# A change to a kernel

A Trainium2 kernel in raw Bass. Each change is traced through the code before it is run; then its result is given, and at the end why.

## The inputs

From the reference program:

~~~python
D_MODEL = 2048
BATCH = 1
SEQ = 256
DEPTH = 2
DEC_BATCH = 8
DEC_SEQ = 4
PAST_LEN = 2048
PAGE_SIZE = 128
N_MIXERS = 2
HEAD_SIZE = 64
N_HEADS = D_MODEL // HEAD_SIZE
DECAY_LORA = max(32, int(round(D_MODEL ** 0.5 * 1.8 / 32)) * 32)
AAA_LORA = max(32, int(round(D_MODEL ** 0.5 * 1.8 / 32)) * 32)
MV_LORA = max(32, int(round(D_MODEL ** 0.5 * 1.3 / 32)) * 32)
GATE_LORA = max(32, int(round(D_MODEL ** 0.8 * 0.6 / 32)) * 32)
GN_EPS = 64e-5
LN_EPS = 1e-5
POOL_WINDOWS = (2, 4, 8, 16)
POOL_GROUPS = len(POOL_WINDOWS)
POOL_GROUP_WIDTH = D_MODEL // POOL_GROUPS
POOL_BUF = max(POOL_WINDOWS) - 1
D_FF = int(math.ceil(8 * D_MODEL / 3 / 256)) * 256
ALPHA = (2 * DEPTH) ** 0.25
BETA = (8 * DEPTH) ** -0.25
N_RWKV = (DEPTH + N_MIXERS - 1) // N_MIXERS
N_POOL = DEPTH // N_MIXERS
kernel_name = "rwkv7_pool_interleaved_deepnorm_step"
_drawn_inputs = setup_inputs
def setup_inputs(seed: int = 0) -> dict:
    key = jax.random.key(seed)
    ks = iter(jax.random.split(key, 40))
    nrm = lambda shape, s: jax.random.normal(next(ks), shape, jnp.float32) * s
    D, H, N = D_MODEL, N_HEADS, HEAD_SIZE
    G, W = POOL_GROUPS, POOL_GROUP_WIDTH
    nv = max(N_RWKV - 1, 1)
    return {
        "x_prompt": nrm((BATCH, SEQ, D), 1.0),
        "x_sample": nrm((DEC_BATCH, DEC_SEQ, D), 1.0),
        "state_wkv": nrm((N_RWKV, DEC_BATCH, H, N, N), 0.3),
        "state_shift": nrm((N_RWKV, DEC_BATCH, D), 1.0),
        "state_pool": nrm((N_POOL, DEC_BATCH, POOL_BUF, D), 1.0),
        "ln_g": 1.0 + nrm((DEPTH, 2, D), 0.05),
        "ln_b": nrm((DEPTH, 2, D), 0.02),
        "rw_mu": jax.random.uniform(next(ks), (N_RWKV, 6, D), jnp.float32),
        "rw_wr": nrm((N_RWKV, D, D), D ** -0.5),
        "rw_wk": nrm((N_RWKV, D, D), D ** -0.5),
        "rw_wv": nrm((N_RWKV, D, D), D ** -0.5),
        "rw_wo": nrm((N_RWKV, D, D), D ** -0.5 * BETA),
        "rw_w0": jax.random.uniform(next(ks), (N_RWKV, D), jnp.float32, -3.0, 1.0),
        "rw_w1": nrm((N_RWKV, D, DECAY_LORA), D ** -0.5),
        "rw_w2": nrm((N_RWKV, DECAY_LORA, D), 0.1 * DECAY_LORA ** -0.5),
        "rw_a0": nrm((N_RWKV, D), 0.1),
        "rw_a1": nrm((N_RWKV, D, AAA_LORA), D ** -0.5),
        "rw_a2": nrm((N_RWKV, AAA_LORA, D), 0.3 * AAA_LORA ** -0.5),
        "rw_v0": nrm((nv, D), 0.1),
        "rw_v1": nrm((nv, D, MV_LORA), D ** -0.5),
        "rw_v2": nrm((nv, MV_LORA, D), 0.3 * MV_LORA ** -0.5),
        "rw_g1": nrm((N_RWKV, D, GATE_LORA), D ** -0.5),
        "rw_g2": nrm((N_RWKV, GATE_LORA, D), GATE_LORA ** -0.5),
        "rw_kk": 0.85 + nrm((N_RWKV, D), 0.05),
        "rw_ka": 1.0 + nrm((N_RWKV, D), 0.05),
        "rw_rk": nrm((N_RWKV, H, N), 0.1),
        "rw_gn_g": 1.0 + nrm((N_RWKV, D), 0.05),
        "rw_gn_b": nrm((N_RWKV, D), 0.02),
        "pool_w": nrm((N_POOL, G, W, W), W ** -0.5 * BETA),
        "pool_scale": 1.0 + nrm((N_POOL, D), 0.1),
        "ffn_w_in": nrm((DEPTH, D, 2 * D_FF), D ** -0.5),
        "ffn_w_down": nrm((DEPTH, D_FF, D), D_FF ** -0.5 * BETA),
    }
def setup_inputs(seed=0):
    import zlib
    import numpy as np
    out = dict(_drawn_inputs(seed))
    spreads = {}
    factors = {'rw_w1': 5.821, 'rw_w2': 5.273, 'rw_kk': 12.206, 'rw_gn_g': 5.953, 'rw_gn_b': 21.806}
    for name, (base, spread) in spreads.items():
        noise = np.random.default_rng([zlib.crc32(name.encode()), seed]).standard_normal(out[name].shape)
        drawn = base * np.exp(spread * noise) if base else spread * noise
        out[name] = jnp.asarray(drawn.astype(out[name].dtype))
    for name, factor in factors.items():
        out[name] = (out[name] * factor).astype(out[name].dtype)
    return out
~~~

## The kernel

This version passes the check below. Parts that the changes do not touch are left out, as marked.

~~~python
from contextlib import ExitStack
import numpy as np
import concourse.bass as bass
from concourse import mybir
F32 = mybir.dt.float32
F32R = mybir.dt.float32r
ACT = mybir.ActivationFunctionType
ALU = mybir.AluOpType
D = 2048
SEQ = 256
NSEQ, NSTEP = 8, 4
NS = NSEQ * NSTEP
T = SEQ + NS
HN = 64
H = D // HN
FF = 5632
P = 128
# ... lines 18 to 28 left out
CH = 64
SLAB = dict(first=4, ffn0=24, pool=176, ffn1=180)
OUT = dict(first=0, o=20, ffn0=36, pool=156, ffn1=172)
FFN_SLABS, FFN_OUTS = 76, 60
# ... lines 33 to 45 left out
MU_ROW = dict(r=0, w=1, k=2, v=3, a=4, g=5)
PCOL = dict(w0=96, a0=112, k_k=128, k_a=144, r_k=160, gn_g=176, gn_b=192, scale=208, ln_g=256, ln_b=320)
def shape_constants():
    i = np.arange(P)[:, None]
    j = np.arange(P)[None, :]
    same = (i // CH) == (j // CH)
    cols = [np.eye(P), np.full((P, P), 1.0 / D), same, same / HN]
    perm = np.concatenate([c.astype(np.float32) for c in cols], 1)
    def level(n, m):
        a, b = np.arange(n)[:, None], np.arange(n)[None, :]
        return (a // (2 * m) == b // (2 * m)) & (a // m % 2 == 1) & (b // m % 2 == 0)
    t4 = np.arange(NS)
    s4 = (t4[:, None] // NSTEP) == (t4[None, :] // NSTEP)
    up, upi = t4[:, None] < t4[None, :], t4[:, None] <= t4[None, :]
    notstart = np.ones(T)
    notstart[0:SEQ:CH] = 0
# ... lines 62 to 72 stand in the diff
        w = 2 << g
        inv[g] = w / np.minimum(w, np.arange(16) + 1).astype(np.float32)
    sel = np.zeros((P, 4, NSEQ, NSTEP), np.float32)
    for g in range(4):
        for b in range(NSEQ):
            for t in range(NSTEP):
                for u in range(max(0, 16 + t - (2 << g)), BUF):
# ... lines 80 to 86 stand in the diff
    def turn(self, i):
        assert self.per == 0 or self.n in (0, self.per), self.n
# ... lines 89 to 93 left out
def build(nc, x_prompt, x_sample, state_wkv, state_shift, state_pool, ln_g, ln_b, rw_mu, rw_wr, rw_wk, rw_wv,
# ... lines 95 to 98 left out
    with ctx:
        base = (nc.sbuf_base + 31) // 32 * 32
        place = {}
        def at(name, shape, dt, offset):
            n = 4
            for s in shape[1:]:
                n *= s
            place[name] = (offset, offset + n)
            return nc.alloc_sbuf_tensor_at(name, shape, dt, offset=base + offset)
# ... lines 108 to 117 left out
        OMU = at("OMU", [P, 96], F32, after("PAR"))
        CP = at("CP", [P, 4 * P], F32, after("OMU"))
# ... lines 120 to 128 left out
        R = at("R", [P, KC, T], F32, after("ML1"))
# ... lines 130 to 146 left out
        MIXV = at("MIXV", [P, KC, T], F32, place["ML0"][0])
# ... lines 148 to 151 left out
        def ring(name, shape, dt=F32):
            t = at(name, shape, dt, off[0])
            off[0] = (place[name][1] + 31) // 32 * 32
            assert off[0] <= place["PAR"][0], (name, off[0])
# ... lines 156 to 185 stand in the diff
        hid = place["MH1"][0]
        HH = at("HH", [P, HG, T], F32R, hid)
        HL = at("HL", [P, HG, T], F32R, after("HH"))
        assert after("HL") <= after("XX")
# ... lines 190 to 208 left out
        IDN = CP[:, 0:P]
        AVG = CP[:, P:2 * P]
        HEADS = CP[:, 2 * P:3 * P]
        HEADAVG = CP[:, 3 * P:4 * P]
        cm = [0]
# ... lines 214 to 230 stand in the diff
        D0, D1 = PS[6], PS[7]
        def one(t, c):
            return t[:, bass.ds(c, 1), :].rearrange("p a t -> p (a t)")
        def chunk(z, i):
            return 2 * i + z.b
        def par(name, c):
            return PAR[:, bass.ds(PCOL[name] + c, 1)]
# ... lines 238 to 279 left out
        hid_self = sem("hid_self")
        stores = sem("stores")
# ... lines 282 to 294 stand in the diff
            def __init__(self, name, steps, b):
                assert len(set(steps)) == len(steps)
                self.sem, self.steps, self.n, self.at = sem(f"{name}_pair{b}"), steps, len(steps), 0
            def done(self, ins, step):
                assert self.steps[self.at % self.n] == step, (step, self.steps[self.at % self.n])
                self.at += 1
                ins.then_inc(self.sem, 1)
# ... lines 302 to 304 left out
        for b, z in enumerate(pairs):
# ... lines 306 to 308 left out
            z.s0in, z.stored, z.store_done = sem(f"s0in{b}"), sem(f"stored{b}"), sem(f"store_done{b}")
# ... lines 310 to 384 left out
        def _(sp):
# ... lines 386 to 466 left out
            for q in range(4):
                cs = slice(q * 512, (q + 1) * 512)
# ... lines 469 to 477 left out
        def _(pool):
# ... lines 479 to 499 left out
            for col, n, src in prow:
                pool.dma_start(PROW[col % P:col % P + n, col // P, :], src).then_inc(prow_in, 16)
            pool.dma_start(shift_p[0], x_prompt[0, SEQ - 1:SEQ, :]).then_inc(stores, 16)
            pool.dma_start(shift_s[0], x_sample[:, NSTEP - 1, :]).then_inc(stores, 16)
            pool.dma_start(pool_s[0][:, 0:BUF - NSTEP, :], state_pool[0][:, NSTEP:BUF, :]).then_inc(stores, 16)
# ... lines 505 to 511 left out
            def results(z, i, more):
# ... lines 513 to 515 left out
                for b2 in range(2):
                    for h in range(2):
                        dst = wkv_s[0].rearrange("(b c) h v k -> c v b h k", c=2)[b2]
                        dst = dst[:, :, bass.ds(4 * i + 2 * z.b + h, 1), :]
                        pool.dma_start(dst.rearrange("v b h k -> v b (h k)"),
                                       z.SOS[b2 * HN:(b2 + 1) * HN, :, h * HN:(h + 1) * HN]).then_inc(z.stored, 16)
                pool.wait_ge(z.stored, 80 * i + 64)
                if more:
                    states(z, i + 1)
# ... lines 525 to 532 stand in the diff
            states(pairs[0], 0)
            pool.wait_ge(xkept, 16)
            pool.wait_ge(mixlo_ready, MIXED)
            states(pairs[1], 0)
# ... lines 537 to 575 left out
        def _(pe):
# ... lines 577 to 616 left out
            for n in range(2, len(FIRST)):
                take_slab(SLAB["first"] + n)
                take_bank(n)
                for k in range(KC):
                    if k % 4 == 0:
                        pe.wait_ge(mixlo_ready, MIX[FIRST[n].rstrip("0123456789")] * KC + k + 4)
                    ins = first(n, k)
                    if FIRST[n] in LAST_USE and k in (3, 7, 11):
# ... lines 625 to 634 stand in the diff
                    value = pe.to_reg(value)
                    pe.wait_ge(const_in, 16)
                pe.wait_ge(steps.sem, value)
            def pair(z, p, i, part, done):
                PA, PB, PC = z.B
                blocks = [(t, h, r) for t in range(2) for h in range(2) for r in range(2)]
# ... lines 641 to 650 left out
                if part == DENSE:
                    def ready(steps, step, turn=0):
                        await_step(steps, step, i, turn)
# ... lines 654 to 698 left out
                def blockwise(bank, col, lhs, rhs):
                    for t, h, r in blocks:
                        u = 2 * t + h
# ... lines 702 to 707 stand in the diff
                    await_step(z.dve, "yout", i, -1)
                    for b in range(4):
                        ins = pe.transpose(PA[:, b * P:(b + 1) * P], z.S0N[:, b, :], IDN)
                    z.pe.done(ins, "s0")
# ... lines 712 to 715 left out
                    await_step(z.nact, "var", i, -1)
# ... lines 717 to 777 stand in the diff
                            for h in range(2):
                                ins = pe.matmul(PA[hr[h], 320 + b * 8:320 + (b + 1) * 8], z.S0T[hr[h], b, :], z.WR[hr[h], b, :],
                                                start=True, stop=True)
                    if lv == 3:
                        await_step(z.dve, "uvx", i)
# ... lines 783 to 785 left out
                    if lv == 4:
                        await_step(z.dve, "snw2", i)
                        for b in range(4):
# ... lines 789 to 817 stand in the diff
                    return
                await_step(z.act, "mv", i)
                await_step(z.dve, "t4", i)
                for t, h, r in blocks:
# ... lines 822 to 827 stand in the diff
                await_step(z.act, "q", i)
                col = lambda t, r: slice(t * P + r * CH, t * P + (r + 1) * CH)
                def state(c):
                    t, rr = c // 2, hr[c % 2]
                    for h in range(2):
                        pe.matmul(PC[hr[h], 384:384 + HN], z.TOK[rr, t, 1, hr[h]], z.U[rr, t, hr[h]],
                                  start=True, stop=False)
                        ins = pe.matmul(PC[hr[h], 384:384 + HN], z.TOK[rr, t, 2, hr[h]], z.TOK[rr, t, 3, hr[h]],
# ... lines 836 to 844 stand in the diff
                    await_step(z.dve, f"st{c - 1}", i)
                    for h in range(2):
# ... lines 847 to 872 stand in the diff
            weave("D" * PHASES[DENSE], pair, (0, 0, DENSE))
            pe.wait_ge(wkv_const, 16)
            def units():
                bank = [D0, D1]
                n = 0
                def take_output(n):
                    if n < 2:
                        pe.wait_ge(pairs[1].dact.sem, pairs[1].dact.value("v", KC // 2 - 1))
                    else:
                        pe.wait_ge(*evicted(n - 2))
                for e, (kind, m, a) in enumerate(UNITS):
                    pe.wait_ge(pc_lo, 3 + ALL + e + 1)
                    slot = e % SLOTS
                    if kind == "gate":
                        for c in range(2):
                            take_output(n)
                            for k in range(2):
                                cs = slice((2 * k + c) * P, (2 * k + c + 1) * P)
# ... lines 891 to 1055 left out
        def _(act):
# ... lines 1057 to 1119 left out
            def flat(t):
                return t.rearrange("p a b -> p (a b)")
# ... lines 1122 to 1138 left out
            def pair(z, p, i, part, done):
                PA, PB, PC = z.B
                def await_step(steps, step, turn=0):
                    act.wait_ge(steps.sem, steps.value(step, i, turn))
# ... lines 1143 to 1154 left out
                if part == DENSE:
                    slots = {0: 2, 1: 3, 2: 4, 3: 5, 4: 6, 6: 7, 7: 8, 8: 9, 9: 10}
                    for ph in range(PHASES[DENSE]):
# ... lines 1158 to 1174 left out
                        if ph == 10:
                            act.wait_ge(pc_used, p * PIECES + 12)
                            await_step(z.dve, "bonv", -1)
# ... lines 1178 to 1192 left out
                if part == FRONT:
                    await_step(z.dve, "csx")
# ... lines 1195 to 1200 left out
                    await_step(z.pe, "s0")
                    z.act.done(act.activation(flat(z.S0T[:, :, :]), PA[:, :], ACT.Copy), "s0t")
                    norm("var")
                    yield
# ... lines 1205 to 1227 stand in the diff
                                                  ACT.Copy), "wr")
                    if lv == 4:
                        await_step(z.pe, "x4")
                        z.act.done(act.activation(flat(z.SOS[:, :, :]), PA[:, :], ACT.Copy), "sos")
                    yield
                    if lv == 1:
                        await_step(z.pe, "t1")
                        z.act.done(act.activation(z.QT[:, :], PA[:, 224:224 + NS], ACT.Copy), "qt")
                    if lv == 4:
                        await_step(z.pe, "t4")
# ... lines 1238 to 1249 left out
                for c in range(1, 4):
                    yield
# ... lines 1252 to 1258 stand in the diff
            begun = pair(pairs[0], 0, 0, DENSE, None)
            for n in range(PHASES[DENSE]):
# ... lines 1261 to 1269 left out
            def units():
                unit_hi(2)
                n = 0
                for e in range(len(UNITS) + 1):
                    unit_hi(e + AHEAD)
                    if e:
                        kind, m, a = UNITS[e - 1]
                        if kind == "gate":
                            for c in range(2 * m, 2 * m + 2):
                                act.wait_ge(yg_ready, c + 1)
                                act.activation(MH[0][:, c, :], R[:, c, :], ACT.Copy).then_inc(ygh_ready, 1)
                        if kind == "early" and a == EARLY - 1:
                            act.wait_ge(pc_used, 3 + ALL + e)
                            act.activation(OP[:, m, :], (D0, D1)[m % 2][:, 0:T], ACT.Copy).then_inc(early_ready, 1)
# ... lines 1284 to 1291 left out
            def third_hi(s0):
                act.wait_ge(raw_landed[2], 16 * (s0 // 4 + 1))
# ... lines 1294 to 1314 left out
            def ffn(layer, n_after):
                for g in range(2):
                    s0 = SLAB[f"ffn{layer}"] + g * FFN_SLABS
                    o0 = OUT[f"ffn{layer}"] + g * FFN_OUTS
                    def up(i, last):
# ... lines 1320 to 1432 left out
        def _(dve):
# ... lines 1434 to 1510 left out
            hr = [slice(0, HN), slice(HN, P)]
# ... lines 1512 to 1527 left out
            def pair(z, p, i, part, done):
                PA, PB, PC = z.B
                def await_step(steps, step, turn=0):
                    dve.wait_ge(steps.sem, steps.value(step, i, turn))
                def link(ins, step):
                    z.dve.done(ins, step)
                    await_step(z.dve, step)
# ... lines 1535 to 1551 left out
                        z.ndve.done(dve.tensor_tensor(y, y, z.BON, ALU.add), "done")
# ... lines 1553 to 1565 left out
                if part == NORM:
# ... lines 1567 to 1571 left out
                    norm("rest")
                    yield
# ... lines 1574 to 1591 stand in the diff
                    dve.scalar_tensor_tensor(out=z.AR[:, 0, :], in0=z.KK, scalar=-1.0, in1=z.CSX[:, :], op0=ALU.mult,
# ... lines 1593 to 1619 stand in the diff
                was = PA[:, 320:384].rearrange("p (b n) -> p b n", b=NSEQ)
# ... lines 1621 to 1659 stand in the diff
                    yield
                if part == FRONT:
                    return
                await_step(z.act, "q")
                z.dve.done(dve.tensor_tensor(z.BON, PB[:, 128:128 + T], z.V, ALU.mult), "bonv")
                yield
                await_step(z.pe, "s0c")
# ... lines 1667 to 1690 left out
            def last_mix(c):
                mu = PAR[:, MU_ROW["v"] * KC + c:MU_ROW["v"] * KC + c + 1]
                to = MIXV[:, c, :]
# ... lines 1694 to 1696 left out
                dve.scalar_tensor_tensor(out=to[:, SEQ:T], in0=XPS[:, c, :], scalar=mu, in1=to[:, SEQ:T],
                                         op0=ALU.mult, op1=ALU.add).then_inc(mt_ready, 1)
# ... lines 1699 to 1705 left out
            for n in range(PHASES[DENSE]):
                for c in range(max(4 * n, 4), min(4 * n + 4, KC)):
                    if c + 1 < KC:
                        last_mix(c + 1)
# ... lines 1710 to 1715 stand in the diff
                    dve.tensor_tensor(ML[0][:, c, :], R[:, c, :], MH[0][:, c, :].bitcast(F32), ALU.subtract)\
                       .then_inc(ygl_ready, 1)
                unit_lo(2)
                for e in range(len(UNITS) + 2):
# ... lines 1720 to 1729 left out
                                dve.wait_ge(z.ndve.sem, z.ndve.value("done", c // 2))
# ... lines 1731 to 1742 left out
                    if 0 <= b < 4:
                        cs = slice(4 * b, 4 * b + 4)
# ... lines 1745 to 1747 left out
                        dve.scalar_tensor_tensor(out=X[:, cs, 1:T + 1], in0=X[:, cs, 1:T + 1], scalar=ALPHA,
                                                 in1=OP[:, cs, :], op0=ALU.mult, op1=ALU.add).then_inc(added, 1)
# ... lines 1750 to 1754 left out
                dve.wait_ge(z.ndve.sem, z.ndve.value("done", KC // 2 - 1))
# ... lines 1756 to 1768 left out
                dve.tensor_tensor(SQ[:, 8:12, :], SQ[:, 8:12, :], SQ[:, 12:16, :], ALU.add).then_inc(ln["pairs"], 1)
# ... lines 1770 to 1953 left out
                    dve.scalar_tensor_tensor(out=X[:, n, 1:T + 1], in0=PS[m][:, 0:T], scalar=par("scale", n),
                                             in1=X[:, n, 1:T + 1], op0=ALU.mult, op1=ALU.add).then_inc(out_free, 1)
# ... lines 1956 to 2003 left out
    for i, shape in enumerate(_OUTS):
# ... lines 2005 to 2008 left out
~~~

## The check

Each version is built for the chip and then run in the instruction-level simulator with its race detector on. The run must end, and the outputs must be finite and agree with the reference within bounds. A version can fail by a data race, a semaphore race, a deadlock, NaN or inf, wrong values, a read of memory that it has not written, or a refusal by the build. The simulator fills memory that was never written with NaN and refuses most reads of bytes that still belong to an earlier tile. The race detector takes semaphore waits and drains, with what follows from them, as order. Queue order serves between TensorE's matmuls and transposes, except in the row-tile case below; on another engine it does not order a compute instruction's write after an earlier compute instruction's read, whatever the distance. It also counts as data races, when nothing orders them, two engines on one PSUM bank and 32-partition quadrant, reads included; two matmuls from different row tiles of one tiling mode into one bank and quadrant; and two Pool instructions in which different Q7 cores both read or both write the same 16 partitions, the cores being counted from each operand's start partition. A wait on an engine's compute instruction covers its earlier compute instructions. Most reads of SBUF or PSUM bytes last written under another tensor's name are refused, padding included.

## Change 1, to the kernel above

~~~diff
--- before.py
+++ after.py
@@ -62,11 +62,10 @@
     notstart[SEQ::NSTEP] = 0
     half = lambda m: np.tile(m, (2, 1))
     ci, cj = np.arange(CH)[:, None], np.arange(CH)[None, :]
-    wkv = [same & (i < j), same & (i <= j), half(ci < cj)] + [half(level(CH, m)) for m in (2, 4, 8, 16, 32)]
+    wkv = [same & (i <= j), half(ci < cj)] + [half(level(CH, m)) for m in (2, 4, 8, 16, 32)]
     wkv += [half(level(CH, 1).T), half(np.eye(CH))]
-    wkv += [np.tile(s4 & up, (4, 1)), np.tile(s4 & upi, (4, 1)), np.tile(level(NS, 1).T, (4, 1)),
-            np.tile(level(NS, 2), (4, 1)), np.tile(np.eye(NS), (4, 1)),
-            np.tile(t4[:, None] // NSTEP == np.arange(NSEQ)[None, :], (4, 1)), np.tile(notstart, (P, 1))]
+    wkv += [np.tile(s4 & up, (4, 1)), np.tile(s4 & upi, (4, 1)),
+            np.tile(t4[:, None] // NSTEP == np.arange(NSEQ)[None, :], (4, 1)), np.tile(notstart, (P, 1)), half(ci >= NS)]
     wkv = np.concatenate([c.astype(np.float32) for c in wkv], 1)
     inv = np.ones((4, 16), np.float32)
     for g in range(4):
@@ -80,7 +79,7 @@
                     sel[b * BUF + u, g, b, t] = 1
     inv = np.concatenate([np.tile(inv.reshape(1, 64), (P, 1)), sel.reshape(P, 128)], 1)
     return perm, wkv, inv.astype(np.float32)
-NW = 256 + 8 * CH + 64 + 32 * 3 + 8 + T
+NW = P + 8 * CH + 64 + 8 + T + 1
 class Chain:
     def __init__(self, eng, sem, per=0):
         self.eng, self.sem, self.per, self.i, self.n = eng, sem, per, 0, 0
@@ -156,30 +155,30 @@
             return t
         CW = ring("CW", [P, NW])
         TILES = dict(
-            K=[P, T], V=[P, T], SG=[P, T], A=[P, T], KK=[P, T], RKP=[P, T], BON=[P, T],
+            UT=[P, 2 * NS], K=[P, T], V=[P, T], SG=[P, T], A=[P, T], KK=[P, T], RKP=[P, T], BON=[P, T],
             S0N=[P, 4, P], S0T=[P, NSEQ, HN],
-            AR=[P, 2, T], BF=[P, T], KF=[P, T],
+            AR=[P, 2, T], BK=[P, 2 * T],
             CS=[P, T], CSX=[P, T], PC=[P, T],
             TOK=[P, 2, 4, P], TS=[P, 3, HN],
-            RB=[P, 2, 2, P], MR=[P, 2, 2, 2 * P], LT=[P, 4, CH], SM=[P, 64],
-            TT=[P, 2, 4, CH],
-            STI=[P, NS], STT=[P, NS], SXL=[P, NS],
-            WR=[P, NSEQ, 8], QT=[P, NS], MVS=[P, HN], UT=[P, NS], YS=[P, NS],
-            ST=[P, 2, HN], SPD=[P, HN], SOP=[HN, P])
-        SHARED = dict(XL=("AR", [P, 4, CH]), MV=("KF", [P, 4, HN]), WT=("CS", [P, 2, P]), Q=("CSX", [P, 4, HN]),
-                      U=("BF", [P, 2, P]), UVX=("S0N", [P, NSEQ, HN]), SOS=("S0N", [P, 4, P]))
+            RB=[P, 2, 2, P], KA=[P, 4, CH], KR=[P, 2, 2, P], LT=[P, 5, CH],
+            TT=[P, 2, 5, CH], XL=[P, 5, CH],
+            WR=[P, NSEQ, 8], QT=[P, NS], MVS=[P, HN], YS=[P, NS],
+            ST=[P, 2, HN], SPD=[P, HN], SOP=[P, HN])
+        SHARED = dict(MV=("BK", 4 * T, [P, 4, HN]), WT=("CS", 0, [P, 2, P]), Q=("CSX", 0, [P, 4, HN]),
+                      U=("BK", 0, [P, 2, P]), UVX=("S0N", 0, [P, NSEQ, HN]), SOS=("S0N", 0, [P, 4, P]))
         class Tiles:
             pass
         pairs = []
         for b in range(2):
             z = Tiles()
             t = {n: ring(f"{n}_{b}", shape) for n, shape in TILES.items()}
-            t |= {n: at(f"{n}_{b}", shape, F32, place[f"{o}_{b}"][0]) for n, (o, shape) in SHARED.items()}
+            t |= {n: at(f"{n}_{b}", shape, F32, place[f"{o}_{b}"][0] + add) for n, (o, add, shape) in SHARED.items()}
             z.K, z.V, z.SG, z.A, z.KK, z.RKP, z.BON = [t[n][:, :] for n in ("K", "V", "SG", "A", "KK", "RKP", "BON")]
-            z.S0N, z.S0T, z.AR, z.BF, z.KF = [t[n] for n in ("S0N", "S0T", "AR", "BF", "KF")]
+            z.BF, z.KF_AT = t["BK"][:, 0:T], T + NS
+            z.S0N, z.S0T, z.AR, z.BK = [t[n] for n in ("S0N", "S0T", "AR", "BK")]
             z.CS, z.CSX, z.PC, z.TOK, z.TS = [t[n] for n in ("CS", "CSX", "PC", "TOK", "TS")]
-            z.RB, z.MR, z.LT, z.SM, z.TT, z.XL = [t[n] for n in ("RB", "MR", "LT", "SM", "TT", "XL")]
-            z.STI, z.STT, z.SXL, z.MV, z.WT, z.Q = [t[n] for n in ("STI", "STT", "SXL", "MV", "WT", "Q")]
+            z.RB, z.KA, z.KR, z.LT, z.TT, z.XL = [t[n] for n in ("RB", "KA", "KR", "LT", "TT", "XL")]
+            z.MV, z.WT, z.Q = [t[n] for n in ("MV", "WT", "Q")]
             z.WR, z.QT, z.MVS, z.UT, z.YS, z.U = [t[n] for n in ("WR", "QT", "MVS", "UT", "YS", "U")]
             z.ST, z.SPD, z.UVX, z.SOS, z.SOP = [t[n] for n in ("ST", "SPD", "UVX", "SOS", "SOP")]
             pairs.append(z)
@@ -214,17 +213,15 @@
         def cw(n):
             cm[0] += n
             return CW[:, cm[0] - n:cm[0]]
-        M_PROD = cw(256)
+        M_INCL = cw(P)
         M_CHUNK = cw(CH)
         M_LEVEL = [cw(CH) for _ in range(5)]
         M_ONE = cw(CH)
         IDC = cw(CH)
         MS_PROD = cw(64)
-        MS_ONE = cw(NS)
-        MS_TWO = cw(NS)
-        IDS = cw(NS)
         MS_SEQ = cw(NSEQ)
         NOTSTART = cw(T)
+        HIGH = cw(1)
         assert cm[0] == NW
         for b, z in enumerate(pairs):
             z.b, z.B, z.YT = b, PS[3 * b:3 * b + 3], TM[:, b, :]
@@ -282,13 +279,13 @@
         final_stores = sem("final_stores")
         levels = [f"{n}{lv}" for lv in range(5) for n in ("x", "t")]
         later = [f"{n}{c}" for c in range(1, 4) for n in ("u", "s")]
-        PE_STEPS = (["s0", "tok", "prod", "two"] + levels + ["q", "s0c"] + later + ["y"])
-        DVE_STEPS = (["cs", "csx", "kt", "kt2", "bfa", "rkp", "feats", "sm", "tit", "stt", "two", "masks"]
-                     + levels[:6] + ["utc", "uvx"] + levels[6:8] + ["snw", "snw2"] + levels[8:]
-                     + ["bonv", "st0"]
+        PE_STEPS = (["s0", "tok", "prod"] + levels + ["q", "s0c"] + later + ["y"])
+        DVE_STEPS = (["cs", "csx", "kt", "kt2", "bfa", "rkp", "feats", "sm", "tit", "ti", "turn", "masks"]
+                     + ["x0", "t0", "turn0", "x1", "t1", "turn1", "x2", "t2", "utc", "turn2", "uvx"]
+                     + ["x3", "t3", "snw", "turn3", "snw2", "x4", "t4", "bonv", "st0"]
                      + [f"{n}{c}" for c in range(1, 4) for n in ("spd", "u", "st")]
                      + ["yr", "yout"])
-        ACT_STEPS = ["decays", "s0t", "tok", "two", "wr", "qt", "sos", "mv", "q", "sop"]
+        ACT_STEPS = ["decays", "s0t", "tok", "wr", "qt", "sos", "mv", "q", "sop"]
         DENSE_STEPS = dict(pe=["w", "kn"], act=["k", "kk", "sq", "sg", "a", "root", "v"], dve=["inv", "unit"])
         NORM_STEPS = dict(pe=["mean", "var"], dve=["cen", "rstd", "norm", "scale", "done"], act=["sq", "var", "sd"])
         class Steps:
@@ -525,8 +522,8 @@
                 value = pool.to_reg(z.act.value("sop", i))
                 pool.wait_ge(const_in, 16)
                 pool.wait_ge(z.act.sem, value)
-                pool.dma_start(wkv_p[0, 0].rearrange("h v k -> v h k")[:, bass.ds(4 * i + 2 * z.b, 2), :],
-                               z.SOP[:, :].rearrange("v (h k) -> v h k", h=2)).then_inc(z.stored, 16)
+                pool.dma_start(wkv_p[0, 0][bass.ds(4 * i + 2 * z.b, 2), :, :].rearrange("h v k -> (h v) k"), z.SOP[:, :])\
+                    .then_inc(z.stored, 16)
                 pool.wait_ge(z.stored, 80 * i + 80)
                 pool.sem_inc(z.store_done, 1)
             pool.wait_ge(slab_used, 2 + SLAB["ffn0"])
@@ -625,10 +622,8 @@
                         ins.then_inc(place_free, 1)
                 ins.then_inc(slab_used, 1)
             hr = [slice(0, HN), slice(HN, P)]
-            def lo32(h):
-                return slice(h * HN, h * HN + 32)
-            def hi32(h):
-                return slice(h * HN + 32, h * HN + 64)
+            def flat(t):
+                return t.rearrange("p a b -> p (a b)")
             def await_step(steps, step, i, turn=0):
                 value = steps.value(step, i, turn)
                 if not isinstance(i, int):
@@ -702,6 +697,12 @@
                         ins = pe.matmul(bank[hr[r], col + u * CH:col + (u + 1) * CH], lhs(hr[r], u), rhs(hr[r], u),
                                         start=True, stop=True)
                     return ins
+                def per_head(bank, col, lhs, rhs):
+                    for q in hr:
+                        x = rhs(q)
+                        n = x.shape[1] * (x.shape[2] if len(x.shape) > 2 else 1)
+                        ins = pe.matmul(bank[q, col:col + n], lhs(q), x, start=True, stop=True)
+                    return ins
                 if part == FRONT:
                     norm("mean")
                     pe.wait_ge(z.s0in, 64 * i + 64)
@@ -717,61 +718,36 @@
                     await_step(z.act, "s0t", i)
                     await_step(z.dact, "v", i)
                     await_step(z.dve, "feats", i)
-                    feats = [z.AR[:, 0, :], z.BF[:, :], z.KF[:, :], z.V]
+                    feats = [z.AR[:, 0, :], z.BF[:, :], z.BK[:, z.KF_AT:2 * T], z.V]
                     for t in range(2):
                         for n, f in enumerate(feats):
                             pe.transpose((PA, PB)[t][:, n * P:(n + 1) * P], f[:, t * P:(t + 1) * P], IDN)
                     for h in range(2):
-                        for n, (f, y) in enumerate(((0, 0), (0, 1), (1, 0), (2, 1), (3, 0), (3, 1))):
-                            c = T + (n // 2) * HN
-                            ins = pe.matmul(PC[h * HN + 32 * y:h * HN + 32 * y + 32, c:c + HN],
-                                            feats[f][hr[h], SEQ:T], CP[hr[h], hr[h]], start=True, stop=True)
+                        q = hr[h]
+                        two = slice(SEQ, SEQ + 2 * NS)
+                        for n, f in enumerate((flat(z.AR[:, :, :])[q, two], z.BK[q, two], z.V[q, T - 2 * NS:T])):
+                            ins = pe.matmul(PC[q, T + n * HN:T + (n + 1) * HN], f, CP[q, q], start=True, stop=True)
                     z.pe.done(ins, "tok")
                     yield
                     await_step(z.act, "tok", i)
-                    for t in range(2):
-                        for h in range(2):
-                            ts = slice(t * P, (t + 1) * P)
-                            pe.matmul((PA, PB)[h][:, ts], z.BF[hr[h], ts], z.AR[hr[h], 1, ts], start=True, stop=True)
-                    for t in range(2):
-                        for h in range(2):
-                            for r in range(2):
-                                cs = slice(t * P + r * CH, t * P + (r + 1) * CH)
-                                pe.matmul((PA, PB)[h][hr[r], 256 + t * CH:256 + (t + 1) * CH], z.BF[hr[h], cs],
-                                          z.AR[hr[h], 0, cs], start=True, stop=True)
-                    for h in range(2):
-                        for y, f in ((0, z.BF), (1, z.KF)):
-                            pe.matmul(PA[h * HN + 32 * y:h * HN + 32 * y + 32, 384:448], f[hr[h], SEQ:T],
-                                      z.AR[hr[h], :, SEQ:T], start=True, stop=True)
-                    def key_products(bank, h):
-                        for t in range(2):
-                            ins = pe.matmul(bank[:, t * 256:(t + 1) * 256], z.KF[hr[h], t * P:(t + 1) * P],
-                                            z.AR[hr[h], :, t * P:(t + 1) * P], start=True, stop=True)
-                        return ins
-                    z.pe.done(key_products(PC, 0), "prod")
-                    yield
-                    await_step(z.dve, "two", i)
-                    blockwise(PB, 0, lambda q, u: z.TT[q, 1, u, :], lambda q, u: IDC[q, :])
-                    for h in range(2):
-                        pe.matmul(PB[lo32(h), 256:256 + NS], z.STT[lo32(h), :], IDS[lo32(h), :], start=True, stop=True)
-                    z.pe.done(key_products(PA, 1), "two")
+                    for f in range(2):
+                        for t, h, r in blocks:
+                            at, c = t * P + r * CH, f * 256 + t * P
+                            ins = pe.matmul((PA, PB)[h][hr[r], c:c + P], z.BK[hr[h], f * z.KF_AT + at:f * z.KF_AT + at + CH],
+                                            z.AR[hr[h], :, at:at + CH], start=True, stop=True)
+                        if f == 0:
+                            per_head(PC, 0, lambda q: z.BK[q, SEQ:SEQ + 2 * NS], lambda q: z.AR[q, :, SEQ:T])
+                    z.pe.done(ins, "prod")
+                    yield
                     yield
                 for lv in LEVELS[part]:
-                    if lv == 0:
-                        await_step(z.dve, "masks", i)
-                    await_step(*((z.act, "two", i) if lv == 0 else (z.dve, f"t{lv - 1}", i)))
+                    await_step(z.dve, f"turn{lv - 1}" if lv else "turn", i)
                     ins = blockwise(PC, 0, lambda q, u: z.LT[q, u, :], lambda q, u: z.TT[q, 0, u, :])
                     if lv == 0:
-                        for h in range(2):
-                            ins = pe.matmul(PA[lo32(h), 64:64 + NS], z.SM[lo32(h), 0:NS], z.STI[lo32(h), :],
-                                            start=True, stop=True)
+                        ins = per_head(PC, 256, lambda q: z.LT[q, 4, :], lambda q: z.TT[q, 0, 4, :])
                     if lv == 1:
-                        for h in range(2):
-                            pe.matmul(PA[lo32(h), 128:128 + HN], z.SM[hi32(h), 0:NS], z.TS[hi32(h), 2, :],
-                                      start=True, stop=True)
-                        for h in range(2):
-                            ins = pe.matmul(PA[hr[h], 192:192 + NS], z.TS[lo32(h), 0, :], z.STT[lo32(h), :],
-                                            start=True, stop=True)
+                        per_head(PA, 128, lambda q: z.LT[q, 4, :], lambda q: z.TS[q, 2, :])
+                        ins = per_head(PA, 192, lambda q: z.TS[q, 0, :], lambda q: z.TT[q, 1, 4, 0:NS])
                     if lv == 2:
                         await_step(z.act, "qt", i)
                         for b in range(NSEQ):
@@ -789,29 +765,19 @@
                             ins = pe.transpose(PA[:, b * P:(b + 1) * P], z.UVX[:, 2 * b:2 * b + 2, :], IDN)
                     z.pe.done(ins, f"x{lv}")
                     yield
+                    if lv == 0:
+                        await_step(z.dve, "masks", i)
                     await_step(z.dve, f"x{lv}", i)
-                    if lv < 4:
-                        ins = blockwise(PB, 0, lambda q, u: z.TT[q, 1, u, :], lambda q, u: z.XL[q, u, :])
-                    ins = blockwise(PB, 256, lambda q, u: z.XL[q, u, :], lambda q, u: z.TT[q, 1, u, :])
+                    ins = blockwise(PB, 0, lambda q, u: z.XL[q, u, :], lambda q, u: z.TT[q, 1, u, :])
                     if lv == 0:
-                        for h in range(2):
-                            ins = pe.matmul(PA[lo32(h), 96:96 + NS], z.SXL[lo32(h), :], z.STT[lo32(h), :],
-                                            start=True, stop=True)
+                        ins = per_head(PB, 256, lambda q: z.XL[q, 4, :], lambda q: z.TT[q, 1, 4, :])
                     if lv == 1:
                         await_step(z.act, "wr", i)
-                        for h in range(2):
-                            ins = pe.matmul(PA[hr[h], 224:224 + NS], z.MVS[lo32(h), :], z.STT[lo32(h), :],
-                                            start=True, stop=True)
+                        ins = per_head(PA, 224, lambda q: z.MVS[q, :], lambda q: z.TT[q, 1, 4, 0:NS])
                     if lv == 2:
-                        for h in range(2):
-                            ins = pe.matmul(PA[lo32(h), 256:256 + HN], z.UT[hr[h], :], CP[hr[h], hr[h]],
-                                            start=True, stop=True)
+                        ins = per_head(PA, 256, lambda q: z.UT[q, :], lambda q: CP[q, q])
                     if lv == 4:
-                        for t in range(2):
-                            for h in range(2):
-                                u = 2 * t + h
-                                ins = pe.matmul(PC[:, 256 + u * HN:256 + (u + 1) * HN], z.MR[:, t, h, 0:P], z.TOK[:, t, 3, hr[h]],
-                                                start=True, stop=True)
+                        ins = blockwise(PC, 256, lambda q, u: z.KA[q, u, :], lambda q, u: z.TOK[q, u // 2, 3, hr[u % 2]])
                     z.pe.done(ins, f"t{lv}")
                     yield
                 if part == FRONT:
@@ -822,6 +788,7 @@
                     pe.matmul((PB, PC)[r][hr[h], t * CH:(t + 1) * CH], z.TOK[hr[r], t, 0, hr[h]],
                               z.TT[hr[r], 1, 2 * t + h, :], start=True, stop=True)
                 blockwise(PA, 0, lambda q, u: z.TT[q, 1, u, :], lambda q, u: z.MV[q, u, :])
+                per_head(PA, 256, lambda q: z.TS[q, 2, :], lambda q: z.LT[q, 4, 32:64])
                 ins = pe.matmul(PB[:, 128:128 + T], HEADS, z.RKP, start=True, stop=True)
                 z.pe.done(ins, "q")
                 yield
@@ -836,9 +803,10 @@
                                         start=False, stop=True)
                     return ins
                 z.pe.done(state(0), "s0c")
-                for h in range(2):
-                    pe.matmul(PA[hr[h], 0:128], z.TOK[:, 0, 3, hr[h]], z.MR[:, 0, h, P:2 * P], start=True,
-                              stop=False)
+                for t in range(2):
+                    for h in range(2):
+                        pe.matmul(PA[hr[h], t * P:(t + 1) * P], z.TOK[:, t, 3, hr[h]], z.KR[:, t, h, :], start=t == 0,
+                                  stop=False)
                 yield
                 for c in range(1, 4):
                     t, rr = c // 2, hr[c % 2]
@@ -847,26 +815,20 @@
                         ins = pe.matmul((PB, PC)[h][rr, 448:512], z.WT[hr[h], t, rr], z.ST[hr[h], c % 2, :],
                                         start=True, stop=True)
                     z.pe.done(ins, f"u{c}")
-                    if c == 2:
-                        for h in range(2):
-                            pe.matmul(PA[hr[h], 128:256], z.TOK[:, 1, 3, hr[h]], z.MR[:, 1, h, P:2 * P], start=True,
-                                      stop=False)
                     for h in range(2):
                         pe.matmul(PA[hr[h], col(t, c % 2)], z.ST[hr[h], c % 2, :],
                                   z.AR[hr[h], 1, c * CH:(c + 1) * CH], start=False, stop=False)
                     yield
                     await_step(z.dve, f"u{c}", i)
                     z.pe.done(state(c), f"s{c}")
-                    if c % 2:
-                        for h in range(2):
-                            pe.matmul(PA[hr[h], t * P:(t + 1) * P], z.U[:, t, hr[h]], z.RB[:, t, h, :],
-                                      start=False, stop=True)
-                    yield
-                for h in range(2):
-                    pe.matmul(PA[hr[h], 256:256 + NS], z.TS[hr[h], 2, :], z.SM[hr[h], 32:64], start=True, stop=True)
+                    if c == 3:
+                        for t in range(2):
+                            for h in range(2):
+                                pe.matmul(PA[hr[h], t * P:(t + 1) * P], z.U[:, t, hr[h]], z.RB[:, t, h, :],
+                                          start=False, stop=t == 1)
+                    yield
                 await_step(z.dve, "st3", i)
-                ins = pe.transpose(PC[0:HN, 128:128 + P], z.ST[:, 0, :], IDN)
-                z.pe.done(ins, "y")
+                z.pe.done(per_head(PC, 128, lambda q: z.ST[q, 0, :], lambda q: CP[q, q]), "y")
                 yield
             pe.wait_ge(lhl_ready, 4)
             pe.wait_ge(out_free, 4 + len(FIRST))
@@ -1205,23 +1167,16 @@
                     await_step(z.pe, "tok")
                     for t in range(2):
                         act.activation(flat(z.TOK[:, t, :, :]), (PA, PB)[t][:, :], ACT.Copy)
-                    z.act.done(act.activation(flat(z.TS[:, :, :]), PC[:, T:T + 3 * HN], ACT.Copy), "tok")
+                    act.activation(flat(z.TS[:, 0:2, :]), PC[:, T:T + 2 * HN], ACT.Copy)
+                    z.act.done(act.activation(z.TS[:, 2, :], PC[:, T + 2 * HN:T + 3 * HN], ACT.Copy, scale=HIGH), "tok")
                     norm("sd")
                     yield
                     yield
-                    await_step(z.pe, "two")
-                    act.activation(flat(z.TT[:, 0, :, :]), PB[:, 0:256], ACT.Copy)
-                    for h in range(2):
-                        q = slice(h * HN, h * HN + 32)
-                        ins = act.activation(z.STI[q, :], PB[q, 256:256 + NS], ACT.Copy)
-                    z.act.done(ins, "two")
                     yield
                 for lv in LEVELS[part]:
                     if lv == 1:
                         await_step(z.pe, "x1")
-                        for h in range(2):
-                            q = slice(h * HN, h * HN + 32)
-                            act.activation(z.MVS[q, :], PA[q, 128:128 + HN], ACT.Copy)
+                        act.activation(z.MVS[:, :], PA[:, 128:128 + HN], ACT.Copy)
                         act.activation(z.WR[:, :, 4:8], z.AR[:, 1, SEQ:T].rearrange("p (b t) -> p b t", b=NSEQ), ACT.Copy)
                         z.act.done(act.activation(z.WR[:, :, 0:4],
                                                   PA[:, 192:192 + NS].rearrange("p (b t) -> p b t", b=NSEQ),
@@ -1252,7 +1207,7 @@
                     yield
                 await_step(z.pe, "y")
                 act.wait_ge(z.store_done, i + 1)
-                z.act.done(act.activation(z.SOP[:, :], PC[0:HN, 128:128 + P], ACT.Copy), "sop")
+                z.act.done(act.activation(z.SOP[:, :], PC[:, 128:128 + HN], ACT.Copy), "sop")
                 yield
             piece_hi(0, 0)
             piece_hi(0, 1)
@@ -1574,18 +1529,21 @@
                     return
                 def bcast(m, n):
                     return m.unsqueeze(1).broadcast_to([P, n, m.shape[1]])
+                def turned(n):
+                    return dve.transpose(z.TT[:, 0, 0:n, :].rearrange("p u t -> p (u t)"),
+                                         z.TT[:, 1, 0:n, :].rearrange("p u t -> p (u t)"))
                 if part == FRONT:
                     await_step(z.dact, "sg")
                     link(dve.tensor_tensor_scan(z.CS[:, :], NOTSTART, z.SG, 0.0, ALU.mult, ALU.add), "cs")
                     z.dve.done(dve.tensor_tensor(z.CSX[:, :], z.CS[:, :], z.SG, ALU.subtract), "csx")
                     norm("cen")
                     await_step(z.dact, "a")
-                    link(dve.tensor_scalar(z.KF[:, :], z.A, -1.0, par("k_a", p), ALU.add, ALU.mult), "kt")
-                    link(dve.scalar_tensor_tensor(out=z.KF[:, :], in0=z.KF[:, :], scalar=1.0, in1=z.K, op0=ALU.add,
+                    link(dve.tensor_scalar(z.RKP, z.A, -1.0, par("k_a", p), ALU.add, ALU.mult), "kt")
+                    link(dve.scalar_tensor_tensor(out=z.K, in0=z.RKP, scalar=1.0, in1=z.K, op0=ALU.add,
                                                   op1=ALU.mult), "kt2")
                     await_step(z.ddve, "unit")
                     z.dve.done(dve.tensor_tensor(z.BF[:, :], z.KK, z.A, ALU.mult), "bfa")
-                    link(dve.scalar_tensor_tensor(out=z.RKP, in0=one(R, p), scalar=par("r_k", p), in1=z.KF[:, :],
+                    link(dve.scalar_tensor_tensor(out=z.RKP, in0=one(R, p), scalar=par("r_k", p), in1=z.K,
                                                   op0=ALU.mult, op1=ALU.mult), "rkp")
                     yield
                     await_step(z.act, "decays")
@@ -1593,27 +1551,36 @@
                                              op1=ALU.mult)
                     dve.tensor_tensor(z.AR[:, 1, :], one(R, p), z.PC[:, :], ALU.mult)
                     dve.tensor_tensor(z.BF[:, :], z.BF[:, :], z.CS[:, :], ALU.mult)
-                    z.dve.done(dve.tensor_tensor(z.KF[:, :], z.KF[:, :], z.CS[:, :], ALU.mult), "feats")
+                    dve.tensor_tensor(z.BK[:, T:T + NS], z.K[:, SEQ:T], z.CS[:, SEQ:T], ALU.mult)
+                    z.dve.done(dve.tensor_tensor(z.BK[:, z.KF_AT:2 * T], z.K[:, 0:SEQ], z.CS[:, 0:SEQ], ALU.mult), "feats")
                     yield
                     yield
                     await_step(z.pe, "prod")
-                    for h in range(2):
-                        dve.tensor_tensor(z.LT[:, h:4:2, :], (PA, PB)[h][:, 256:384].rearrange("p (t s) -> p t s", t=2),
-                                          bcast(M_CHUNK, 2), ALU.mult)
-                    link(dve.tensor_tensor(z.SM[:, :], PA[:, 384:448], MS_PROD, ALU.mult), "sm")
-                    link(dve.tensor_tensor(z.TT[:, 1, :, :], z.LT[:, :, :], bcast(M_ONE, 4), ALU.mult), "tit")
-                    link(dve.tensor_tensor(z.STT[:, :], z.SM[:, 0:NS], MS_ONE, ALU.mult), "stt")
-                    dve.tensor_tensor(z.TT[:, 1, :, :], z.TT[:, 1, :, :], bcast(IDC, 4), ALU.add)
-                    for h in range(2):
-                        dve.tensor_tensor(z.RB[:, :, h, :], (PA, PB)[h][:, 0:256].rearrange("p (t s) -> p t s", t=2),
-                                          bcast(M_PROD[:, P:2 * P], 2), ALU.mult)
-                    z.dve.done(dve.tensor_tensor(z.STT[:, :], z.STT[:, :], IDS, ALU.add), "two")
-                    for h in range(2):
-                        if h:
-                            await_step(z.pe, "two")
-                        ins = dve.tensor_tensor(z.MR[:, :, h, :], (PC, PA)[h][:, :].rearrange("p (t n) -> p t n", t=2),
-                                                bcast(M_PROD, 2), ALU.mult)
-                    z.dve.done(ins, "masks")
+                    def products(f, h, n):
+                        return (PA, PB)[h][:, 256 * f:256 * (f + 1)].rearrange("p (t n s) -> p t n s", t=2, n=2)[:, :, n, :]
+                    def strict(to, f, h):
+                        return dve.tensor_tensor(to[:, h:4:2, :], products(f, h, 0), bcast(M_CHUNK, 2), ALU.mult)
+                    def diagonal(to, f, h):
+                        four = [P, 2, 2, CH]
+                        return dve.tensor_tensor(to[:, :, h, :].rearrange("p t (j s) -> p t j s", j=2),
+                                                 products(f, h, 1).unsqueeze(2).broadcast_to(four),
+                                                 M_INCL.rearrange("p (j s) -> p j s", j=2).unsqueeze(1).broadcast_to(four),
+                                                 ALU.mult)
+                    strict(z.LT, 0, 0)
+                    strict(z.LT, 0, 1)
+                    z.dve.done(dve.tensor_tensor(z.LT[:, 4, :], PC[:, 0:64], MS_PROD, ALU.mult), "sm")
+                    strict(z.KA, 1, 0)
+                    await_step(z.dve, "sm")
+                    z.dve.done(dve.tensor_tensor(z.TT[:, 1, :, :], z.LT[:, :, :], bcast(M_ONE, 5), ALU.mult), "tit")
+                    strict(z.KA, 1, 1)
+                    await_step(z.dve, "tit")
+                    z.dve.done(dve.tensor_tensor(z.TT[:, 1, :, :], z.TT[:, 1, :, :], bcast(IDC, 5), ALU.add), "ti")
+                    diagonal(z.RB, 0, 0)
+                    await_step(z.dve, "ti")
+                    z.dve.done(turned(5), "turn")
+                    diagonal(z.RB, 0, 1)
+                    diagonal(z.KR, 1, 0)
+                    z.dve.done(diagonal(z.KR, 1, 1), "masks")
                     yield
                     norm("rest")
                     yield
@@ -1621,39 +1588,31 @@
                 seqs = lambda t: t.rearrange("p (b t) -> p b t", b=NSEQ)
                 for lv in LEVELS[part]:
                     await_step(z.pe, f"x{lv}")
-                    if lv == 0:
-                        for h in range(2):
-                            q = slice(h * HN, h * HN + 32)
-                            dve.tensor_tensor(z.SXL[q, :], PA[q, 64:64 + NS], MS_TWO[q, :], ALU.mult)
+                    n = 4 if lv else 5
                     if lv == 2:
                         await_step(z.act, "qt")
-                        dve.tensor_tensor(seqs(z.UT[:, :]), was[:, :, 0:4], seqs(z.QT[:, :]), ALU.add)
+                        dve.tensor_tensor(seqs(z.UT[:, 0:NS]), was[:, :, 0:4], seqs(z.QT[:, :]), ALU.add)
                         dve.tensor_copy(seqs(z.YS[:, :]), was[:, :, 4:8])
-                    z.dve.done(dve.tensor_tensor(z.XL[:, :, :], PC[:, 0:256].rearrange("p (u t) -> p u t", u=4),
-                                                 bcast(M_LEVEL[lv], 4), ALU.mult), f"x{lv}")
+                    z.dve.done(dve.tensor_tensor(z.XL[:, 0:n, :], PC[:, 0:n * CH].rearrange("p (u t) -> p u t", u=n),
+                                                 bcast(M_LEVEL[lv], n), ALU.mult), f"x{lv}")
                     yield
                     await_step(z.pe, f"t{lv}")
-                    if lv == 0:
-                        for h in range(2):
-                            q = slice(h * HN, h * HN + 32)
-                            dve.tensor_tensor(z.STT[q, :], PA[q, 96:96 + NS], z.STT[q, :], ALU.add)
+                    transposed = z.TT[:, 1, 0:n, :].rearrange("p u t -> p (u t)")
+                    z.dve.done(dve.tensor_tensor(transposed, PB[:, 0:n * CH], transposed, ALU.add), f"t{lv}")
+                    if lv == 2:
+                        z.dve.done(dve.tensor_tensor(z.TS[:, 2, :], PA[:, 256:256 + HN], z.TS[:, 2, :], ALU.add), "utc")
+                    if lv == 3:
+                        z.dve.done(dve.tensor_tensor(z.UVX[:, :, :], PA[:, :].rearrange("p (b v) -> p b v", b=NSEQ),
+                                                     z.S0T[:, :, :], ALU.add), "snw")
                     if lv < 4:
-                        ins = dve.tensor_tensor(z.TT[:, :, :, :].rearrange("p n u t -> p (n u t)"), PB[:, :],
-                                                z.TT[:, :, :, :].rearrange("p n u t -> p (n u t)"), ALU.add)
-                    else:
-                        ins = dve.tensor_tensor(z.TT[:, 1, :, :].rearrange("p u t -> p (u t)"), PB[:, 256:512],
-                                                z.TT[:, 1, :, :].rearrange("p u t -> p (u t)"), ALU.add)
-                    z.dve.done(ins, f"t{lv}")
+                        await_step(z.dve, f"t{lv}")
+                        z.dve.done(turned(4), f"turn{lv}")
                     if lv == 2:
-                        for h in range(2):
-                            q = slice(h * HN, h * HN + 32)
-                            ins = dve.tensor_copy(z.TS[q, 2, :], PA[q, 256:256 + HN])
-                        link(ins, "utc")
+                        await_step(z.dve, "utc")
                         z.dve.done(dve.tensor_tensor(z.UVX[:, :, :], bcast(z.TS[:, 2, :], NSEQ),
                                                      MS_SEQ.unsqueeze(2).broadcast_to([P, NSEQ, HN]), ALU.mult), "uvx")
                     if lv == 3:
-                        link(dve.tensor_tensor(z.UVX[:, :, :], PA[:, :].rearrange("p (b v) -> p b v", b=NSEQ),
-                                               z.S0T[:, :, :], ALU.add), "snw")
+                        await_step(z.dve, "snw")
                         ends = seqs(z.PC[:, SEQ:T])[:, :, NSTEP - 1:NSTEP]
                         z.dve.done(dve.tensor_tensor(z.UVX[:, :, :], z.UVX[:, :, :],
                                                      ends.broadcast_to([P, NSEQ, HN]), ALU.mult), "snw2")
@@ -1710,6 +1669,8 @@
                     mix_lo("v", c)
                 next(begun)
             dve.wait_ge(wkv_const, 16)
+            for z in pairs:
+                dve.memset(z.UT[:, NS:2 * NS], 0.0)
             def units():
                 def gate_lo(c):
                     dve.wait_ge(ygh_ready, c + 1)
~~~

### Trace

1. Hunks in order. Constants: `M_INCL` (128 wide) replaces the 256-wide product mask, the small masks go, and `HIGH` is added. `TILES`/`SHARED`: `BK` replaces `BF`/`KF`, `KA`/`KR` replace `MR`, `LT`/`TT`/`XL` gain a fifth slot, `UT` is doubled and placed first, `SOP` is reshaped. Steps: "two" goes, "ti" and "turn*" come. Pool: the `SOP` store. PE: `per_head`, new tok, prod, levels, q, output accumulation and final state. ACT: `TS`, `MVS`, `SOP`. DVE: keys in `z.K`, masks, `turned`, sample block in slot 4, memset of the `UT` padding.

2. Does `CW` agree with its slices? The list gives 128 + 64 + 5·64 + 64 + 64 + 64 + 8 + 288 + 1 = 1001. `NW = P + 8 * CH + 64 + 8 + T + 1` is 128 + 512 + 64 + 8 + 288 + 1 = 1001, and the `cw` calls run in the same order. `half(ci >= NS)` is 128×1, so `HIGH` is 0 on rows 0..31 of each head and 1 on 32..63.

3. Space. Per pair the new list totals 9344 floats, against 9280 before: 256 B more, 512 B for two. `CW` falls from 1224 to 1001 floats, about 864 B with rounding. The ring shrinks.

4. Overlays. `BK` has 576 columns: `BF` 0..287, sample keys 288..319, prompt keys from `KF_AT` = 320 to 575. `MV` covers 288..543 and `U` 0..255. In the next turn "bfa" rewrites 0..287, the two "feats" writes cover 288..575, and only then does PE read (`await_step(z.dve, "feats", i)`). No byte of `MV` or `U` is read as `BK`.

5. Is the key chain ordered? `kt` writes `RKP`, linked; `kt2` reads it and rewrites `z.K` in place, linked; "rkp" rewrites `RKP` after its reader was awaited. The feats read `z.K`, later than before. ACT's next write of `K` is in a left-out dense phase. An ACT instruction queued after its FRONT wait on "tok" is ordered after these reads, because PE awaited "feats" before "tok". The placement of the phases is not printed; this remains a small doubt.

6. tok. `flat(z.AR)[q, 256:320]` is 32 sample columns of part 0, then 32 prompt columns of part 1. `BK[q, 256:320]` is sample b, then sample k. `V[q, 224:288]` puts sample V in rows 32..63. Outputs lie in PC 288..479, inside the bank, with heads in different quadrants. ACT scales the third by `HIGH`, so `TS[2]` is zero low and V high. `HIGH` was loaded under `wkv_const`, which PE awaited before this work; ACT waits for PE's "tok", so the load is ordered.

7. prod. With t=0,h=0,r=0,f=0: rows 0..63 of PA, columns 0..127; t=1,h=1,r=1,f=1: rows 64..127 of PB, columns 384..511. Head 0 writes only PA and head 1 only PB, so differing row tiles do not meet in one bank and quadrant. `products` reads column 256f + 128t + 64n + s, the same layout. The sample product goes to PC 0..63 by `per_head`, whose row and column tiles both follow the head.

8. `diagonal` copies each chunk product into both column halves, and `M_INCL` keeps the one where row chunk equals column chunk. The operands have three free dimensions (t, j, s), and only one tensor input is in PSUM. `strict` gives u = 2t + h, as `blockwise` expects.

9. `turned` transposes 32×32 blocks in place, by the Trainium skill's Vector engine page. Are 64×64 matrices turned wrongly? After initialisation `TT` has diagonal blocks of 2; after levels 0..3, blocks of 4, 8, 16, 32. Off-diagonal 32-blocks are zero. Level 4 makes them nonzero, but `if lv < 4` skips the turn. The result is right at every use.

10. Sample block. `LT[4]` has b rows low, k rows high, a columns low, r columns high. `M_ONE`, `M_LEVEL[0]` and `IDC` never couple the halves, so the upper-left 32×32 of `TT[1,4]` is the inverse wanted and the lower right holds finite unused values. Level 0 is m=2, enough for four steps. At lv 1, `LT[4]` against `TS[2]` sums only the high V rows, since the low ones are zero. `TS[0]` and `MVS` against `TT[1,4,0:32]` meet zeros in the high rows. Nothing spurious enters.

11. `UT` transposed gives the low 32 rows, and its zero padding gives zero high rows; "utc" adds them to `TS[2]`, giving u low and V high. In q, `TS[2]` against `LT[4,32:64]` is then b·r u + k·r V: the sample output, in PA 256..287, as the old code placed it.

12. DVE step order: cs, csx, kt, kt2, bfa, rkp, feats, sm, tit, ti, turn, masks, then x0, t0, turn0; lv 2 gives x2, t2, utc, turn2, uvx; lv 3 gives x3, t3, snw, turn3, snw2. It matches `DVE_STEPS`. Yields replace the removed "two" phase on PE and ACT.

13. Same-engine write after read: `t0` rewrites `TT[1]`, which "turn" read. DVE waits for PE "t0", and PE awaited "turn" before x0. For lv 1..4, PE x{lv} awaited turn{lv-1}. A turn's overwrite of `TT[0]` follows PE x{lv}. `tit` to `ti` to `turn` each have a wait.

14. Banks. x0 writes PC after "turn", which follows "sm", the only DVE reader of PC there. Masks still read PA and PB; t0 writes PB after "masks". PA at lv 1 follows it too. Between t1 and x2, `z.act, "qt"` guards PA.

15. Output accumulation. `start=t == 0` clears the bits of PA in each head's quadrants; t=1 then finds clear bits and overwrites 128..255. Columns 256..287 keep their data, since the PSUM page of the Trainium skill says only bits are cleared. The `ST` and `U` terms add; both `U` terms come at c=3, before "y". Each accumulates once.

16. Final state: per head `ST[k, v]` against identity gives v rows, k columns, so `SOP` is (h v) by k; the store view `(h v) k` is 128×64. This matches the old output.

17. The memset of `UT[:, 32:64]` precedes later DVE steps, and PE awaits "x2" before reading, so it is written in time. Does `UT_1` overlie bytes still in use? Pool delays `states(pairs[1],0)` until `xkept` and `mixlo_ready`, so pair 1 does overlie earlier data. Queue order alone would not protect against DVE's own mix reads. The placement at that offset and the guard before `wkv_const` are left out, so this neither closes nor fails.

18. No printed line yields wrong values, a missing writer or a cycle. The open risks are the `UT_1` memset against an earlier occupant and the later reads of `z.K`; either would be a data race. The riskiest new access that closes is the in-place update of `TT[1]` after `turned`, closed by ``await_step(z.dve, f"turn{lv - 1}" if lv else "turn", i)``. The forecast is a pass.

Verdict before the run: it passes the check (chance of passing: 69 in 100).

### Result

The version passed the check. It also gave the right result on a Trainium2 chip.

## Why change 1 passed

A near version read memory that it had not written, or went out of bounds:

~~~text
RuntimeError: Attempt to read data for sbuf tensor BK_0_122 (id: 79) accessed memory that's potentially conflicting with
  - BF_0_102 (line 106, 
~~~

From that version to this one:

~~~diff
--- before.py
+++ after.py
@@ -158,5 +158,5 @@
             UT=[P, 2 * NS], K=[P, T], V=[P, T], SG=[P, T], A=[P, T], KK=[P, T], RKP=[P, T], BON=[P, T],
             S0N=[P, 4, P], S0T=[P, NSEQ, HN],
-            AR=[P, 2, T], BF=[P, T], KF=[P, T],
+            AR=[P, 2, T], BK=[P, 2 * T],
             CS=[P, T], CSX=[P, T], PC=[P, T],
             TOK=[P, 2, 4, P], TS=[P, 3, HN],
@@ -165,6 +165,6 @@
             WR=[P, NSEQ, 8], QT=[P, NS], MVS=[P, HN], YS=[P, NS],
             ST=[P, 2, HN], SPD=[P, HN], SOP=[P, HN])
-        SHARED = dict(BK=("BF", [P, 2 * T]), MV=("KF", [P, 4, HN]), WT=("CS", [P, 2, P]), Q=("CSX", [P, 4, HN]),
-                      U=("BF", [P, 2, P]), UVX=("S0N", [P, NSEQ, HN]), SOS=("S0N", [P, 4, P]))
+        SHARED = dict(MV=("BK", 4 * T, [P, 4, HN]), WT=("CS", 0, [P, 2, P]), Q=("CSX", 0, [P, 4, HN]),
+                      U=("BK", 0, [P, 2, P]), UVX=("S0N", 0, [P, NSEQ, HN]), SOS=("S0N", 0, [P, 4, P]))
         class Tiles:
             pass
@@ -173,9 +173,8 @@
             z = Tiles()
             t = {n: ring(f"{n}_{b}", shape) for n, shape in TILES.items()}
-            t |= {n: at(f"{n}_{b}", shape, F32, place[f"{o}_{b}"][0]) for n, (o, shape) in SHARED.items()}
-            assert place[f"KF_{b}"][0] == place[f"BF_{b}"][1]
+            t |= {n: at(f"{n}_{b}", shape, F32, place[f"{o}_{b}"][0] + add) for n, (o, add, shape) in SHARED.items()}
             z.K, z.V, z.SG, z.A, z.KK, z.RKP, z.BON = [t[n][:, :] for n in ("K", "V", "SG", "A", "KK", "RKP", "BON")]
-            z.BK, z.KF_AT = t["BK"], T + NS
-            z.S0N, z.S0T, z.AR, z.BF = [t[n] for n in ("S0N", "S0T", "AR", "BF")]
+            z.BF, z.KF_AT = t["BK"][:, 0:T], T + NS
+            z.S0N, z.S0T, z.AR, z.BK = [t[n] for n in ("S0N", "S0T", "AR", "BK")]
             z.CS, z.CSX, z.PC, z.TOK, z.TS = [t[n] for n in ("CS", "CSX", "PC", "TOK", "TS")]
             z.RB, z.KA, z.KR, z.LT, z.TT, z.XL = [t[n] for n in ("RB", "KA", "KR", "LT", "TT", "XL")]
~~~

A place easily broken is the sample product, whose operand `z.BK[q, SEQ:SEQ + 2 * NS]`, like `z.BK[q, two]` in tok before it, spans columns 256 to 319: 32 columns of the b feature and 32 of the sample keys. One operand therefore crosses what used to be two tensors, `BF` and `KF`.

The check's rule decides it: most reads of bytes last written under another tensor's name are refused. The near version kept `BF` and `KF` as tensors of their own and laid `BK` over them in `SHARED`. "bfa" and the later decay multiply wrote `z.BF` under the name BF_0, and the read through BK_0 was refused, as the message says by name.

Here `BK=[P, 2 * T]` is the only tensor of the three and `z.BF, z.KF_AT = t["BK"][:, 0:T], T + NS` makes BF a slice of it, so those writes carry BK's name. `U` and `MV` still overlie BK under their own names, at columns 0 to 255 and 288 to 543. Before the next read, "bfa" rewrites 0 to 287 and the two feature writes cover 288 to 319 and 320 to 575. The PE waits with `await_step(z.dve, "feats", i)`.

The trace in hindsight. The forecast was right. Step 4 decided it: the recount of 288, 320, 575 and 543 holds, and every column is rewritten as BK before the PE reads. It did not say that BF must be a view of BK rather than a tensor beneath it, which is what the near run shows; the last step named `TT[1]` as the riskiest access instead.



The totals 1001, 9344 and 9280 recount correctly. Step 5 rested on left-out dense phases for the later write of `K`, and step 17 on left-out placement for the `UT_1` memset. The pass shows no race the detector sees in either; that pair 1 overlies earlier data stays a guess.

To carry over. When two neighbouring tiles are merged so that one operand can cross them, check that every writer uses a view of the merged tensor, and that any other tensor overlaid on it is fully rewritten under the merged name before the next read.
